# A change to a kernel

A Trainium2 kernel in Tile. Each change is traced through the code before it is run; then its result is given, and at the end why.

## The inputs

From the reference program:

~~~python
D_MODEL = 1024
BATCH = 1
SEQ = 1024
DEPTH = 2
D_MIX = D_MODEL
A_WIDTH = D_MIX // 2
A_GROUPS = 8
A_GDIM = A_WIDTH // A_GROUPS
CHUNK = 128
B_HEADS = 8
HEAD_DIM = (D_MIX - A_WIDTH) // B_HEADS
B_WIDTH = B_HEADS * HEAD_DIM
IDX_HEADS = 8
IDX_DIM = HEAD_DIM
TOPK_MAX = 256
Q_BLOCK = 128
ROPE_THETA = 10000.0
LN_EPS = 1e-5
ALPHA = (2.0 * DEPTH) ** 0.25
BETA = (8.0 * DEPTH) ** -0.25
SPLITS = (A_WIDTH, A_WIDTH, A_WIDTH, B_WIDTH, HEAD_DIM, HEAD_DIM, B_WIDTH,
          IDX_HEADS * IDX_DIM, IDX_DIM, IDX_HEADS)
D_IN = sum(SPLITS)
SPLIT_POINTS = tuple(int(p) for p in np.cumsum(SPLITS)[:-1])
kernel_name = "hymba_gmlp_dsa_deepnorm_adaln"
_drawn_inputs = setup_inputs
def setup_inputs(seed: int = 0) -> dict:
    key = jax.random.key(seed)
    ks = jax.random.split(key, 14)
    f32 = jnp.float32
    x = jax.random.normal(ks[0], (BATCH, SEQ, D_MODEL), f32)
    c = jax.random.normal(ks[1], (BATCH, D_MODEL), f32)
    offs = jax.random.randint(ks[2], (BATCH, 1), 0, 1024, dtype=jnp.int32)
    positions = (offs + jnp.arange(SEQ, dtype=jnp.int32)[None, :]).astype(jnp.int32)
    w_ada = 0.5 * D_MODEL ** -0.5 * jax.random.normal(ks[3], (DEPTH, D_MODEL, 3 * D_MODEL), f32)
    gate_one = jnp.concatenate([jnp.zeros((2 * D_MODEL,), f32), jnp.ones((D_MODEL,), f32)])
    b_ada = gate_one[None] + 0.02 * jax.random.normal(ks[4], (DEPTH, 3 * D_MODEL), f32)
    w_in = D_MODEL ** -0.5 * jax.random.normal(ks[5], (DEPTH, D_MODEL, D_IN), f32)
    v_norm_g = 1.0 + 0.02 * jax.random.normal(ks[6], (DEPTH, A_WIDTH), f32)
    v_norm_b = 0.02 * jax.random.normal(ks[7], (DEPTH, A_WIDTH), f32)
    w_spatial = CHUNK ** -0.5 * jax.random.normal(ks[8], (DEPTH, A_GROUPS, CHUNK, CHUNK), f32)
    b_spatial = 1.0 + 0.02 * jax.random.normal(ks[9], (DEPTH, A_GROUPS, CHUNK), f32)
    xavier = math.sqrt(2.0 / (D_MIX + D_MODEL))
    w_out = BETA * xavier * jax.random.normal(ks[10], (DEPTH, D_MIX, D_MODEL), f32)
    ln_g = 1.0 + 0.02 * jax.random.normal(ks[11], (DEPTH, D_MODEL), f32)
    ln_b = 0.02 * jax.random.normal(ks[12], (DEPTH, D_MODEL), f32)
    return {"x": x, "c": c, "positions": positions, "w_ada": w_ada, "b_ada": b_ada,
            "w_in": w_in, "v_norm_g": v_norm_g, "v_norm_b": v_norm_b,
            "w_spatial": w_spatial, "b_spatial": b_spatial, "w_out": w_out,
            "ln_g": ln_g, "ln_b": ln_b}
def setup_inputs(seed=0):
    import zlib
    import numpy as np
    out = dict(_drawn_inputs(seed))
    spreads = {}
    factors = {'v_norm_g': 26.204, 'v_norm_b': 27.34, 'b_spatial': 8.0}
    for name, (base, spread) in spreads.items():
        noise = np.random.default_rng([zlib.crc32(name.encode()), seed]).standard_normal(out[name].shape)
        drawn = base * np.exp(spread * noise) if base else spread * noise
        out[name] = __import__('jax').numpy.asarray(drawn.astype(out[name].dtype))
    for name, factor in factors.items():
        out[name] = (out[name] * factor).astype(out[name].dtype)
    return out
~~~

## The kernel

This version passes the check below.

~~~python
import math
from contextlib import ExitStack
import concourse.bass as bass
import concourse.tile as tile
from concourse import mybir
from concourse.masks import make_identity
F32 = mybir.dt.float32
F32R = mybir.dt.float32r
BF16 = mybir.dt.bfloat16
F16 = mybir.dt.float16
I32 = mybir.dt.int32
AF = mybir.ActivationFunctionType
ALU = mybir.AluOpType
PSUM = bass.MemoryType.PSUM
P = 128
D = 1024
S = 1024
DEPTH = 2
NK = D // P
NB = S // P
HALF = 512
TOP = 256
EPS = 1e-5
ALPHA = (2.0 * DEPTH) ** 0.25
SCALE = 64 ** -0.5
NEG = -3.0e38
MAGIC = 12582912.0
TWO_PI = 2.0 * math.pi
C_U, C_V, C_ZA, C_Q, C_K, C_ZB, C_QI, C_KI = 0, 512, 1024, 1536, 2048, 2176, 2688, 3200
D_IN = 3272
def two_pi_parts():
    parts, rest = [], TWO_PI
    for _ in range(4):
        e = math.floor(math.log2(rest)) - 7
        p = math.floor(rest / 2.0 ** e) * 2.0 ** e
        parts.append(p)
        rest -= p
    parts.append(rest)
    return parts
class Trunk:
    def __init__(self, ctx, tc, a):
        self.tc, self.nc, self.a = tc, tc.nc, a
        self.sb = ctx.enter_context(tc.tile_pool(name="sb", bufs=1))
        self.ps = ctx.enter_context(tc.tile_pool(name="ps", bufs=1, space=PSUM))
        self.cnt = 0
        self.bufs = dict(big=4, wraw=2, whi=2, wlo=2, p4=6, sc=2, row=2, q=2, g=12, ya=1, kd=2, vv=1,
                         gate=1, gb=2)
        self.pbufs = dict(acc=3, s=2, pt=2, o=1)
    def t(self, tag, shape, dt=F32, bufs=None):
        self.cnt += 1
        return self.sb.tile(shape, dt, tag=tag, bufs=bufs or self.bufs[tag], name=f"{tag}_{self.cnt}")
    def p(self, tag, shape=(P, 512), dt=F32):
        self.cnt += 1
        return self.ps.tile(list(shape), dt, tag=tag, bufs=self.pbufs[tag], name=f"p{tag}_{self.cnt}")
    def small(self, shape=(P, 8), dt=F32, tag="sm", bufs=24):
        self.cnt += 1
        return self.sb.tile(list(shape), dt, tag=tag, bufs=bufs, name=f"{tag}_{self.cnt}")
    def dram(self, name, shape, dt=F32):
        return self.tc.dram_tile(list(shape), dt, name=name)
    def copy(self, dst, src):
        self.nc.sync.dma_start(dst.bitcast(F32), src.bitcast(F32))
    def consts(self):
        nc, a = self.nc, self.a
        self.ident = self.t("ident", [P, P], bufs=1)
        make_identity(nc, self.ident)
        self.mask3 = self.t("mask3", [P, 3 * P], bufs=1)
        nc.gpsimd.memset(self.mask3[:, 0:2 * P], 0.0)
        nc.gpsimd.memset(self.mask3[:, 2 * P:], NEG)
        nc.gpsimd.affine_select(out=self.mask3[:, P:2 * P], in_=self.mask3[:, P:2 * P],
                                compare_op=ALU.is_ge, fill=NEG, base=0,
                                pattern=[[-1, P]], channel_multiplier=1)
        self.mhalf = self.t("mhalf", [P, 1], bufs=1)
        nc.gpsimd.memset(self.mhalf, -0.5)
        self.invf = self.t("invf", [P, 1], bufs=1)
        nc.sync.dma_start(self.invf, a["inv_freq"])
        cT = self.t("cT", [P, NK], bufs=1)
        nc.sync.dma_start(cT, a["c"].rearrange("o (k p) -> p (o k)", p=P), allow_slow_non_contiguous=True)
        self.cond = self.t("cond", [P, NK], bufs=1)
        nc.scalar.activation(self.cond, cT, AF.Silu)
        self.cs_dram = self.dram("cs_tab", [2, P, S])
        self.q_dram = [[self.dram(f"q{l}{w}", [4, 8, 32, S], F32R) for w in range(2)] for l in range(DEPTH)]
        self.zs_dram = [self.dram(f"zs{l}", [4, P, S]) for l in range(DEPTH)]
        self.r_dram = [self.dram(f"r{l}", [S, D]) for l in range(DEPTH)]
        self.x1_dram = self.dram("x1", [S, D])
    def rope_tables(self):
        nc, a = self.nc, self.a
        pi = self.t("p4", [P, S], I32)
        nc.sync.dma_start(pi, a["positions"].partition_broadcast(P) if len(a["positions"].shape) == 1
                          else a["positions"][0].partition_broadcast(P))
        ang = self.t("p4", [P, S])
        nc.vector.tensor_copy(ang, pi)
        nc.vector.tensor_scalar(ang, ang, self.invf[:, 0:1], None, op0=ALU.mult)
        kk = self.t("p4", [P, S])
        nc.vector.tensor_scalar(kk, ang, 1.0 / TWO_PI, MAGIC, op0=ALU.mult, op1=ALU.add)
        nc.vector.tensor_scalar(kk, kk, MAGIC, None, op0=ALU.subtract)
        for part in two_pi_parts():
            nc.vector.scalar_tensor_tensor(ang, kk, -part, ang, op0=ALU.mult, op1=ALU.add)
        nc.vector.tensor_scalar(ang, ang, 3.1415925, -3.1415925, op0=ALU.min, op1=ALU.max)
        self.sin = self.t("p4", [P, S])
        nc.scalar.activation(self.sin, ang, AF.Sin)
        half = self.t("p4", [P, S])
        nc.scalar.activation(half, ang, AF.Sin, scale=0.5)
        nc.vector.tensor_tensor(half, half, half, op=ALU.mult)
        self.cos = half
        nc.vector.tensor_scalar(self.cos, half, -2.0, 1.0, op0=ALU.mult, op1=ALU.add)
        nc.sync.dma_start(self.cs_dram[0], self.cos)
        nc.sync.dma_start(self.cs_dram[1], self.sin)
    def reload_tables(self):
        self.cos = self.t("p4", [P, S])
        self.nc.sync.dma_start(self.cos, self.cs_dram[0])
        self.sin = self.t("p4", [P, S])
        self.nc.sync.dma_start(self.sin, self.cs_dram[1])
    def ada(self, l, tags):
        nc, a = self.nc, self.a
        self.modT = self.small((P, 16), tag="modT", bufs=2)
        n = 0
        for grp in range(3):
            acc = [self.p("acc") for _ in range(2)]
            m = P if grp == 2 else 1
            b = self.t("gb", [m, D])
            src = a["b_ada"][l, grp * D:(grp + 1) * D]
            nc.sync.dma_start(b, src.partition_broadcast(m))
            for k in range(NK):
                tag = tags[n % len(tags)]
                n += 1
                w = self.t(tag, [P, D])
                nc.sync.dma_start(w, a["w_ada"][l, k * P:(k + 1) * P, grp * D:(grp + 1) * D])
                lhs = self.cond[:, k:k + 1]
                if m == P:
                    lhs = lhs.to_broadcast([P, P])
                for c in range(2):
                    nc.tensor.matmul(acc[c][:m], lhs, w[:, c * 512:(c + 1) * 512],
                                     start=(k == 0), stop=(k == NK - 1))
            if grp < 2:
                row = self.t("gate", [1, D])
                for c in range(2):
                    nc.vector.tensor_tensor(row[:, c * 512:(c + 1) * 512], acc[c][:1],
                                            b[:, c * 512:(c + 1) * 512], op=ALU.add)
                pt = self.p("pt")
                for j in range(NK):
                    nc.tensor.transpose(pt[:, j:j + 1], row[0:1, j * P:(j + 1) * P], self.ident[0:1, 0:1])
                nc.vector.tensor_scalar(self.modT[:, grp * NK:(grp + 1) * NK], pt[:, :NK],
                                        float(grp), None, op0=ALU.add)
            else:
                self.gate = self.t("gate", [P, D])
                for c in range(2):
                    nc.vector.tensor_tensor(self.gate[:, c * 512:(c + 1) * 512], acc[c],
                                            b[:, c * 512:(c + 1) * 512], op=ALU.add)
    def ln_stats(self, src, n=D):
        nc = self.nc
        ch = n // 512
        st = self.small((P, 2, 6), tag="bn", bufs=4)
        for c in range(ch):
            nc.vector.bn_stats(st[:, c, :], src[:, c * 512:(c + 1) * 512])
        mv = self.small((P, 2), tag="mv", bufs=4)
        nc.vector.bn_aggr(mv, st[:, :ch, :])
        rs = self.small((P, 1), tag="rs", bufs=4)
        nc.vector.tensor_scalar(rs, mv[:, 1:2], EPS, None, op0=ALU.add)
        nc.gpsimd.tensor_tensor(rs, rs, self.mhalf, op=ALU.pow)
        return mv, rs
    def norm(self, dst, src, mv, rs):
        self.nc.vector.tensor_scalar(dst, src, mv[:, 0:1], rs[:, 0:1], op0=ALU.subtract, op1=ALU.mult)
    def alloc_hT(self, half):
        self.hh[half] = self.t("big", [P, NK, HALF], F32R)
        self.hl[half] = self.t("big", [P, NK, HALF], F32R)
    def hT_block(self, b, xrow):
        nc = self.nc
        half, c0 = b // 4, (b % 4) * P
        if b % 4 == 0:
            self.alloc_hT(half)
        mv, rs = self.ln_stats(xrow)
        n = self.t("row", [P, D])
        self.norm(n, xrow, mv, rs)
        h = self.t("q", [P, NK, P])
        for kk in range(2):
            pt = self.p("pt")
            for k in range(4):
                kf = kk * 4 + k
                nc.tensor.transpose(pt[:, k * P:(k + 1) * P], n[:, kf * P:(kf + 1) * P], self.ident)
            for k in range(4):
                kf = kk * 4 + k
                nc.scalar.activation(h[:, kf, :], pt[:, k * P:(k + 1) * P], AF.Identity,
                                     bias=self.modT[:, kf:kf + 1], scale=self.modT[:, NK + kf:NK + kf + 1])
        hh, hl = self.hh[half][:, :, c0:c0 + P], self.hl[half][:, :, c0:c0 + P]
        nc.vector.tensor_copy(hh, h)
        nc.gpsimd.tensor_tensor(hl, h, hh.bitcast(F32), op=ALU.subtract)
    def split(self, hi, lo, src):
        self.nc.scalar.activation(hi, src, AF.Copy)
        self.nc.gpsimd.tensor_tensor(lo, src, hi.bitcast(F32), op=ALU.subtract)
    def load_pair(self, l, c0, rope):
        nc, w_in = self.nc, self.a["w_in"]
        hi = [self.t("whi", [P, NK, P], F32R) for _ in range(2)]
        lo = [self.t("wlo", [P, NK, P], F32R) for _ in range(2)]
        for kk in range(2):
            raw = self.t("wraw", [P, 4, 256])
            nc.sync.dma_start(raw, w_in[l, kk * 512:(kk + 1) * 512, c0:c0 + 256].rearrange("(k p) c -> p k c", p=P))
            for j in range(2):
                ks = slice(kk * 4, kk * 4 + 4)
                if rope:
                    rv = raw.rearrange("p k (h two d) -> p k h two d", h=4, two=2)[:, :, :, j, :]
                    self.split(hi[j][:, ks, :].rearrange("p k (h d) -> p k h d", h=4),
                               lo[j][:, ks, :].rearrange("p k (h d) -> p k h d", h=4), rv)
                else:
                    self.split(hi[j][:, ks, :], lo[j][:, ks, :], raw[:, :, j * P:(j + 1) * P])
        return hi, lo
    def load_kv(self, l):
        nc, w_in = self.nc, self.a["w_in"]
        hi = [self.t("whi", [P, NK, P], F32R) for _ in range(2)]
        lo = [self.t("wlo", [P, NK, P], F32R) for _ in range(2)]
        r1 = self.t("wraw", [P, NK, P])
        nc.sync.dma_start(r1, w_in[l, :, C_K:C_K + 128].rearrange("(k p) c -> p k c", p=P))
        r2 = self.t("wraw", [P, NK, 72])
        nc.sync.dma_start(r2, w_in[l, :, C_KI:C_KI + 72].rearrange("(k p) c -> p k c", p=P))
        for j, d0, d1, src in ((0, 0, 32, r1[:, :, 0:32]), (0, 32, 64, r2[:, :, 0:32]), (0, 64, 128, r1[:, :, 64:128]),
                               (1, 0, 32, r1[:, :, 32:64]), (1, 32, 64, r2[:, :, 32:64]), (1, 64, 72, r2[:, :, 64:72])):
            self.split(hi[j][:, :, d0:d1], lo[j][:, :, d0:d1], src)
        return hi, lo
    def project(self, hi, lo, half, m=P, t0=0, tn=HALF):
        nc = self.nc
        acc = self.p("acc")
        hh, hl = self.hh[half], self.hl[half]
        for k in range(NK):
            for i, (w, h) in enumerate(((hi, hh), (hi, hl), (lo, hh))):
                nc.tensor.matmul(acc[:m, :tn], w[:, k, :m], h[:, k, t0:t0 + tn],
                                 start=(k == 0 and i == 0), stop=(k == NK - 1 and i == 2))
        return acc
    def rope(self, pa, pb, m, t0, tn, T):
        nc = self.nc
        cos, sin = self.cos[:m, t0:t0 + tn], self.sin[:m, t0:t0 + tn]
        sa, sb_ = T(), T()
        nc.scalar.activation(sa[:m, :tn], pa[:m, :tn], AF.Copy)
        nc.scalar.activation(sb_[:m, :tn], pb[:m, :tn], AF.Copy)
        o1, t1, o2, t2 = T(), T(), T(), T()
        nc.vector.tensor_tensor(o1[:m, :tn], sa[:m, :tn], cos, op=ALU.mult)
        nc.vector.tensor_tensor(t1[:m, :tn], sb_[:m, :tn], sin, op=ALU.mult)
        nc.vector.tensor_tensor(o1[:m, :tn], o1[:m, :tn], t1[:m, :tn], op=ALU.subtract)
        nc.gpsimd.tensor_tensor(o2[:m, :tn], sb_[:m, :tn], cos, op=ALU.mult)
        nc.gpsimd.tensor_tensor(t2[:m, :tn], sa[:m, :tn], sin, op=ALU.mult)
        nc.gpsimd.tensor_tensor(o2[:m, :tn], o2[:m, :tn], t2[:m, :tn], op=ALU.add)
        return o1[:m, :tn], o2[:m, :tn]
    def G(self, dt=F32):
        return self.t("g", [P, 512], dt)
    def kv(self, l):
        nc = self.nc
        hi, lo = self.load_kv(l)
        self.KD = [self.t("kd", [P, S], F32R) for _ in range(2)]
        self.KI = [self.t("p4", [P, S], F32R) for _ in range(2)]
        self.V = self.t("vv", [P, NB, P], F32R)
        self.wi = self.small((P, NB, 8), tag="wi", bufs=2)
        for half in range(2):
            t0 = half * HALF
            pa = self.project(hi[0], lo[0], half)
            pb = self.project(hi[1], lo[1], half, m=72)
            vt = self.G()
            nc.scalar.activation(vt[64:128], pa[64:128], AF.Copy)
            wt = self.G()
            nc.scalar.activation(wt[64:72], pb[64:72], AF.Copy)
            o = self.rope(pa, pb, 64, t0, HALF, self.G)
            for hf in range(2):
                oh = self.G(F32R)[:64]
                nc.scalar.activation(oh, o[hf], AF.Copy)
                ol = self.G(F32R)[:64]
                nc.gpsimd.tensor_tensor(ol, o[hf], oh.bitcast(F32), op=ALU.subtract)
                for w, src in enumerate((oh, ol)):
                    for dup in range(2):
                        q0 = dup * 64 + hf * 32
                        self.copy(self.KD[w][q0:q0 + 32, t0:t0 + HALF], src[0:32])
                        self.copy(self.KI[w][q0:q0 + 32, t0:t0 + HALF], src[32:64])
            pt = self.p("pt")
            for b in range(4):
                nc.tensor.transpose(pt[:, b * 72:b * 72 + 64], vt[64:128, b * P:(b + 1) * P], self.ident[64:128, 64:128])
                nc.tensor.transpose(pt[:, b * 72 + 64:b * 72 + 72], wt[64:72, b * P:(b + 1) * P], self.ident[64:72, 64:72])
            pv = pt[:, :288].rearrange("p (b c) -> p b c", b=4)
            bs = slice(half * 4, half * 4 + 4)
            nc.scalar.activation(self.V[:, bs, 0:64], pv[:, :, 0:64], AF.Copy)
            nc.vector.tensor_tensor(self.V[:, bs, 64:128], pv[:, :, 0:64], self.V[:, bs, 0:64].bitcast(F32), op=ALU.subtract)
            nc.vector.tensor_scalar(self.wi[:, bs, :], pv[:, :, 64:72], float(8 ** -0.5), None, op0=ALU.mult)
    def queries(self, l, which, pair):
        nc = self.nc
        c0 = (C_Q, C_QI)[which] + pair * 256
        hi, lo = self.load_pair(l, c0, True)
        for half in range(2):
            h0, tn = (256, 256) if (which == 1 and half == 0) else (0, HALF)
            t0 = half * HALF + h0
            pa = self.project(hi[0], lo[0], half, t0=h0, tn=tn)
            pb = self.project(hi[1], lo[1], half, t0=h0, tn=tn)
            o = self.rope(pa, pb, P, t0, tn, self.G)
            for hf in range(2):
                oh = self.G(F32R)[:, :tn]
                nc.scalar.activation(oh, o[hf], AF.Copy)
                ol = self.G(F32R)[:, :tn]
                nc.gpsimd.tensor_tensor(ol, o[hf], oh.bitcast(F32), op=ALU.subtract)
                for w, src in enumerate((oh, ol)):
                    self.copy(
                        self.q_dram[l][which][w * 2 + hf, pair * 4:pair * 4 + 4, :, t0:t0 + tn].rearrange("h d t -> (h d) t"), src)
    def load_q(self, l, which, i):
        q = self.t("q", [P, 8, P], F32R)
        for s in range(4):
            self.copy(q[s * 32:(s + 1) * 32],
                                   self.q_dram[l][which][s, :, :, i * P:(i + 1) * P].rearrange("h d t -> d h t"))
        return q
    def v_path(self, l):
        nc, a = self.nc, self.a
        self.ya = self.t("ya", [P, 4, S])
        for pr in range(2):
            hi, lo = self.load_pair(l, C_V + pr * 256, False)
            for j in range(2):
                for half in range(2):
                    acc = self.project(hi[j], lo[j], half)
                    nc.scalar.activation(self.ya[:, pr * 2 + j, half * HALF:(half + 1) * HALF], acc, AF.Copy)
    def sgu(self, l):
        nc, a = self.nc, self.a
        raw = self.t("wraw", [P, 8, P])
        nc.sync.dma_start(raw, a["w_spatial"][l].rearrange("g t s -> t g s"))
        nc.gpsimd.affine_select(out=raw, in_=raw, compare_op=ALU.is_ge, fill=0.0, base=0,
                                pattern=[[0, 8], [-1, P]], channel_multiplier=1)
        wsp = self.t("p4", [P, 8, P])
        for hh in range(2):
            pt = self.p("pt")
            for g in range(4):
                nc.tensor.transpose(pt[:, g * P:(g + 1) * P], raw[:, hh * 4 + g, :], self.ident)
            nc.scalar.activation(wsp[:, hh * 4:hh * 4 + 4, :], pt.rearrange("p (g t) -> p g t", g=4), AF.Copy)
        vgb = self.t("p4", [P, 2, 512])
        nc.sync.dma_start(vgb[:, 0, :], a["v_norm_g"][l].partition_broadcast(P))
        nc.sync.dma_start(vgb[:, 1, :], a["v_norm_b"][l].partition_broadcast(P))
        bs = self.t("bs", [P, 4, P], bufs=1)
        for g in range(2):
            nc.sync.dma_start(bs[g * 64:(g + 1) * 64], a["b_spatial"][l].rearrange("(j g) t -> g j t", g=2)[g].partition_broadcast(64))
        for c in range(NB):
            cs = slice(c * P, (c + 1) * P)
            pt = self.p("pt")
            for j in range(4):
                nc.tensor.transpose(pt[:, j * P:(j + 1) * P], self.ya[:, j, cs], self.ident)
            mv, rs = self.ln_stats(pt, 512)
            vn = self.G()
            self.norm(vn, pt, mv, rs)
            nc.gpsimd.tensor_tensor(vn, vn, vgb[:, 0, :], op=ALU.mult)
            nc.gpsimd.tensor_tensor(vn, vn, vgb[:, 1, :], op=ALU.add)
            mx = self.p("pt")
            for g in range(8):
                nc.tensor.matmul(mx[(g % 2) * 64:(g % 2) * 64 + 64, (g // 2) * P:(g // 2) * P + P],
                                 vn[:, g * 64:(g + 1) * 64], wsp[:, g, :], start=True, stop=True)
            nc.vector.tensor_tensor(self.ya[:, :, cs], mx.rearrange("p (j t) -> p j t", j=4), bs, op=ALU.add)
    def u_za(self, l, which, pr):
        nc = self.nc
        hi, lo = self.load_pair(l, (C_U, C_ZA)[which] + pr * 256, False)
        for j in range(2):
            for half in range(2):
                acc = self.project(hi[j], lo[j], half)
                y = self.ya[:, pr * 2 + j, half * HALF:(half + 1) * HALF]
                if which == 0:
                    nc.vector.tensor_tensor(y, y, acc, op=ALU.mult)
                else:
                    g = self.G()
                    nc.scalar.activation(g, acc, AF.Silu)
                    nc.gpsimd.tensor_tensor(y, y, g, op=ALU.mult)
    def zb(self, l, pr):
        nc = self.nc
        hi, lo = self.load_pair(l, C_ZB + pr * 256, False)
        for j in range(2):
            for half in range(2):
                acc = self.project(hi[j], lo[j], half)
                g = self.G()
                nc.scalar.activation(g, acc, AF.Silu)
                nc.sync.dma_start(self.zs_dram[l][pr * 2 + j, :, half * HALF:(half + 1) * HALF], g)
    def chunks(self, i):
        n = max((i + 1) * P, 256)
        return [(0, n)] if n <= 512 else [(0, n // 2), (n // 2, n // 2)]
    def scores(self, l, i):
        nc = self.nc
        n = (i + 1) * P
        q = self.load_q(l, 1, i)
        sc = self.t("sc", [P, S])
        for c0, w in self.chunks(i):
            for h in range(8):
                pl = self.p("s")
                for x in range(2):
                    nc.tensor.matmul(pl[:, :w], q[:, h, :], self.KI[x][:, c0:c0 + w], start=(x == 0), stop=(x == 1))
                r = self.G()
                nc.scalar.activation(r[:, :w], pl[:, :w], AF.Relu, scale=SCALE)
                wsc = self.wi[:, i, h:h + 1]
                if h == 0:
                    nc.vector.tensor_scalar(sc[:, c0:c0 + w], r[:, :w], wsc, None, op0=ALU.mult)
                else:
                    nc.vector.scalar_tensor_tensor(sc[:, c0:c0 + w], r[:, :w], wsc, sc[:, c0:c0 + w], op0=ALU.mult, op1=ALU.add)
        nc.vector.tensor_tensor(sc[:, i * P:n], sc[:, i * P:n], self.mask3[:, P:2 * P], op=ALU.add)
        return sc
    def count(self, sc, n, thr, op):
        nc = self.nc
        j = self.t("g", [P, S], BF16)
        cnt = self.small((P, 1), tag="cnt", bufs=8)
        nc.vector.tensor_scalar(j[:, :n], sc[:, :n], thr, None, op0=op, op1=ALU.add, accum_out=cnt)
        return cnt
    def select(self, sc, i):
        nc = self.nc
        n = (i + 1) * P
        cnt = self.count(sc, n, 0.0, ALU.is_ge)
        m = self.small((P, 1), I32, tag="bi", bufs=24)
        nc.vector.tensor_scalar(m, cnt, float(TOP), -1.0, op0=ALU.is_lt, op1=ALU.mult)
        f = self.small((P, 1), I32, tag="bi", bufs=24)
        nc.vector.tensor_scalar(f, m, 1 << 30, None, op0=ALU.bitwise_xor)
        yield
        for b in range(30, -1, -1):
            cnt = self.count(sc, n, f.bitcast(F32), ALU.is_ge)
            dec = self.small((P, 1), I32, tag="bi", bufs=24)
            nc.vector.tensor_scalar(dec, cnt, float(TOP), float(1 << b), op0=ALU.is_lt, op1=ALU.mult)
            f2 = self.small((P, 1), I32, tag="bi", bufs=24)
            nc.vector.scalar_tensor_tensor(f2, f, (1 << b) >> 1, dec, op0=ALU.bitwise_xor, op1=ALU.bitwise_xor)
            f = f2
            yield
        thr = f.bitcast(F32)
        cge = self.count(sc, n, thr, ALU.is_ge)
        eq = self.t("g", [P, S], F16)
        ceq = self.small((P, 1), tag="cnt", bufs=8)
        nc.vector.tensor_scalar(eq[:, :n], sc[:, :n], thr, None, op0=ALU.is_equal, op1=ALU.add, accum_out=ceq)
        room = self.small((P, 1), tag="cnt", bufs=8)
        nc.vector.tensor_tensor(room, ceq, cge, op=ALU.subtract)
        nc.vector.tensor_scalar(room, room, float(TOP), None, op0=ALU.add)
        pre = self.t("g", [P, S], F16)
        nc.vector.tensor_tensor_scan(pre[:, :n], eq[:, :n], eq[:, :n], 0.0, op0=ALU.add, op1=ALU.max)
        nc.vector.scalar_tensor_tensor(eq[:, :n], pre[:, :n], room, eq[:, :n], op0=ALU.is_gt, op1=ALU.mult)
        nc.vector.scalar_tensor_tensor(sc[:, :n], sc[:, :n], thr, eq[:, :n], op0=ALU.is_lt, op1=ALU.max)
        nc.gpsimd.tensor_scalar(sc[:, :n], sc[:, :n], NEG, 0.0, op0=ALU.mult, op1=ALU.add)
        yield
    def attention(self, l, i, mask):
        nc = self.nc
        q = self.load_q(l, 0, i)
        zs = self.t("g", [P, 4, P])
        nc.sync.dma_start(zs, self.zs_dram[l][:, :, i * P:(i + 1) * P].rearrange("j p t -> p j t"))
        y = self.t("g", [P, 4, P])
        ch = self.chunks(i)
        n = ch[-1][0] + ch[-1][1]
        for g in range(2):
            pr = []
            for h in range(4):
                pm = self.t("p4", [P, S])
                mx = self.small((P, 2), tag="mx", bufs=8)
                for ci, (c0, w) in enumerate(ch):
                    ps = self.p("s")
                    for x in range(2):
                        nc.tensor.matmul(ps[:, :w], q[:, g * 4 + h, :], self.KD[x][:, c0:c0 + w], start=(x == 0), stop=(x == 1))
                    nc.vector.tensor_tensor_reduce(pm[:, c0:c0 + w], ps[:, :w], mask[:, c0:c0 + w], scale=1.0, scalar=NEG,
                                                   op0=ALU.add, op1=ALU.max, accum_out=mx[:, ci:ci + 1])
                nb = self.small((P, 1), tag="nb", bufs=8)
                nc.vector.tensor_scalar(nb, mx[:, 0:1], mx[:, len(ch) - 1:len(ch)], -SCALE, op0=ALU.max, op1=ALU.mult)
                den = self.small((P, 1), tag="den", bufs=8)
                nc.scalar.activation(pm[:, :n], pm[:, :n], AF.Exp, bias=nb, scale=SCALE, accum_out=den)
                rd = self.small((P, 1), tag="rd", bufs=8)
                nc.vector.reciprocal(rd, den)
                nc.gpsimd.tensor_scalar(pm[:, :n], pm[:, :n], rd, 0.0, op0=ALU.mult, op1=ALU.add)
                pr.append(pm)
                yield
            o = self.p("o")
            for kt in range(i + 1):
                pt = self.p("pt")
                for h in range(4):
                    nc.tensor.transpose(pt[:, h * P:(h + 1) * P], pr[h][:, kt * P:(kt + 1) * P], self.ident)
                ph = self.t("g", [P, 512], F32R)
                nc.scalar.activation(ph, pt, AF.Copy)
                pl = self.t("g", [P, 512], F32R)
                nc.vector.tensor_tensor(pl, pt, ph.bitcast(F32), op=ALU.subtract)
                nc.tensor.matmul(o, self.V[:, kt, :], ph, start=(kt == 0), stop=False)
                nc.tensor.matmul(o, self.V[:, kt, :], pl, start=False, stop=(kt == i))
                yield
            tmp = self.G()
            nc.scalar.activation(tmp[0:64], o[64:128], AF.Copy)
            ov = o.rearrange("p (j e t) -> p j e t", j=2, e=2)
            tv = tmp.rearrange("p (j e t) -> p j e t", j=2, e=2)
            for e in range(2):
                nc.vector.tensor_tensor(y[e * 64:e * 64 + 64, 2 * g:2 * g + 2, :], ov[0:64, :, e, :], tv[0:64, :, e, :], op=ALU.add)
            yield
        nc.vector.tensor_tensor(y, y, zs, op=ALU.mult)
        return y
    def load_wout(self, l, part):
        nc = self.nc
        hi = self.t("big", [P, 4, D], F32R)
        lo = self.t("big", [P, 4, D], F32R)
        for k in range(4):
            raw = self.t("wraw", [P, D])
            nc.sync.dma_start(raw, self.a["w_out"][l, part * 512 + k * P:part * 512 + (k + 1) * P, :])
            nc.gpsimd.tensor_tensor(raw, raw, self.gate, op=ALU.mult)
            self.split(hi[:, k, :], lo[:, k, :], raw)
        return hi, lo
    def out_mm(self, w, y, nh):
        nc = self.nc
        acc = self.p("acc")
        (wh, wl), (yh, yl) = w, y
        cs = slice(nh * 512, (nh + 1) * 512)
        for k in range(4):
            for i, (s, m) in enumerate(((yh, wh), (yh, wl), (yl, wh))):
                nc.tensor.matmul(acc, s[:, k, :], m[:, k, cs], start=(k == 0 and i == 0), stop=(k == 3 and i == 2))
        return acc
    def split_y(self, y):
        yh = self.t("g", [P, 4, P], F32R)
        yl = self.t("g", [P, 4, P], F32R)
        self.split(yh, yl, y)
        return yh, yl
    def out_top(self, l, i, w):
        nc = self.nc
        rows = slice(i * P, (i + 1) * P)
        x = self.t("row", [P, D])
        nc.sync.dma_start(x, self.xin[l][rows, :])
        y = self.split_y(self.ya[:, :, rows])
        for nh in range(2):
            acc = self.out_mm(w, y, nh)
            xs = x[:, nh * 512:(nh + 1) * 512]
            nc.vector.scalar_tensor_tensor(xs, xs, ALPHA, acc, op0=ALU.mult, op1=ALU.add)
        nc.sync.dma_start(self.r_dram[l][rows, :], x)
    def out_bottom(self, l, i, w, y):
        nc = self.nc
        rows = slice(i * P, (i + 1) * P)
        r = self.t("row", [P, D])
        nc.sync.dma_start(r, self.r_dram[l][rows, :])
        ys = self.split_y(y)
        for nh in range(2):
            acc = self.out_mm(w, ys, nh)
            rs_ = r[:, nh * 512:(nh + 1) * 512]
            nc.vector.tensor_tensor(rs_, rs_, acc, op=ALU.add)
        mv, rs = self.ln_stats(r)
        self.norm(r, r, mv, rs)
        nc.gpsimd.tensor_tensor(r, r, self.lg, op=ALU.mult)
        nc.gpsimd.tensor_tensor(r, r, self.lb, op=ALU.add)
        nc.sync.dma_start(self.xout[l][rows, :], r)
        return r
    def run(self, upto=None):
        nc, a = self.nc, self.a
        self.consts()
        self.rope_tables()
        self.xin = [a["x"][0], self.x1_dram]
        self.xout = [self.x1_dram, a["out"][0]]
        self.hh, self.hl = [None, None], [None, None]
        self.ada(0, ["wraw", "whi", "wlo", "p4"])
        for b in range(NB):
            x = self.t("row", [P, D])
            nc.sync.dma_start(x, self.xin[0][b * P:(b + 1) * P, :])
            self.hT_block(b, x)
        for l in range(DEPTH):
            if l:
                self.reload_tables()
            self.kv(l)
            for pair in range(2):
                self.queries(l, 1, pair)
            masks = {0: self.mask3[:, P:], 1: self.mask3}
            for i in range(2, NB):
                pass
            self.v_path(l)
            self.sgu(l)
            for pair in range(2):
                self.queries(l, 0, pair)
            for pr in range(2):
                self.u_za(l, 0, pr)
                self.u_za(l, 1, pr)
            for pr in range(2):
                self.zb(l, pr)
            wt = self.load_wout(l, 0)
            wb = self.load_wout(l, 1)
            self.lg = self.t("gb", [P, D])
            self.lb = self.t("gb", [P, D])
            nc.sync.dma_start(self.lg, a["ln_g"][l].partition_broadcast(P))
            nc.sync.dma_start(self.lb, a["ln_b"][l].partition_broadcast(P))
            for i in range(NB):
                self.out_top(l, i, wt)
            if l + 1 < DEPTH:
                self.ada(l + 1, ["wraw"])
                self.lg = self.t("gb", [P, D])
                self.lb = self.t("gb", [P, D])
                nc.sync.dma_start(self.lg, a["ln_g"][l].partition_broadcast(P))
                nc.sync.dma_start(self.lb, a["ln_b"][l].partition_broadcast(P))
            for i in range(NB):
                if i >= 2:
                    sc = self.scores(l, i)
                    for _ in self.select(sc, i):
                        pass
                    masks[i] = sc
                g = self.attention(l, i, masks[i])
                while True:
                    try:
                        next(g)
                    except StopIteration as e:
                        y = e.value
                        break
                r = self.out_bottom(l, i, wb, y)
                if l + 1 < DEPTH and i < 4:
                    self.hT_block(i, r)
            if l + 1 < DEPTH:
                for b in range(4, NB):
                    x = self.t("row", [P, D])
                    nc.sync.dma_start(x, self.xin[l + 1][b * P:(b + 1) * P, :])
                    self.hT_block(b, x)
def body(tc, **a):
    with ExitStack() as ctx:
        Trunk(ctx, tc, a).run()
_INS = ["x", "c", "positions", "w_ada", "b_ada", "w_in", "v_norm_g", "v_norm_b",
        "w_spatial", "b_spatial", "w_out", "ln_g", "ln_b"]
def kernel(**inputs):
    import numpy as np
    import concourse.bacc as bacc
    from concourse.bass_utils import run_bass_kernel_spmd
    nc = bacc.Bacc("TRN2", target_bir_lowering=False, num_devices=1)
    arrays, args = {}, {}
    f = (np.float64(10000.0) ** (-np.arange(0, 64, 2) / 64.0)).astype(np.float32)
    inputs = dict(inputs, inv_freq=np.tile(f, 4).reshape(P, 1))
    for name in _INS + ["inv_freq"]:
        arr = np.ascontiguousarray(inputs[name])
        arrays[f"in_{name}"] = arr
        args[name] = nc.dram_tensor(f"in_{name}", arr.shape, mybir.dt.from_np(arr.dtype), kind="ExternalInput").ap()
    args["out"] = nc.dram_tensor("out_0", (1, S, D), F32, kind="ExternalOutput").ap()
    with tile.TileContext(nc) as tc:
        body(tc, **args)
    r = run_bass_kernel_spmd(nc, [arrays], core_ids=[0])
    return r.results[0]["out_0"]
~~~

## The check

Each version is built for the chip and then run in the instruction-level simulator with its race detector on. The run must end, and the outputs must be finite and agree with the reference within bounds. A version can fail by a data race, a semaphore race, a deadlock, NaN or inf, wrong values, a read of memory that it has not written, or a refusal by the build. The simulator fills memory that was never written with NaN and refuses most reads of bytes that still belong to an earlier tile. Tile gives a tile its slot at its first write; tiles of one tag take their slots in the order in which the code first writes them, while other ready work may be reordered; a deadlock over slots is found when the kernel is built.

## Change 1, to the kernel above

~~~diff
--- before.py
+++ after.py
@@ -43,8 +43,7 @@
         self.sb = ctx.enter_context(tc.tile_pool(name="sb", bufs=1))
         self.ps = ctx.enter_context(tc.tile_pool(name="ps", bufs=1, space=PSUM))
         self.cnt = 0
-        self.bufs = dict(big=4, wraw=2, whi=2, wlo=2, p4=6, sc=2, row=2, q=2, g=12, ya=1, kd=2, vv=1,
-                         gate=1, gb=2)
+        self.bufs = dict(big=4, wraw=2, whi=2, wlo=2, p4=5, sc=2, row=2, q=2, g=12, ya=1, kd=2, vv=1, gb=2)
         self.pbufs = dict(acc=3, s=2, pt=2, o=1)
     def t(self, tag, shape, dt=F32, bufs=None):
         self.cnt += 1
@@ -81,6 +80,7 @@
         self.q_dram = [[self.dram(f"q{l}{w}", [4, 8, 32, S], F32R) for w in range(2)] for l in range(DEPTH)]
         self.zs_dram = [self.dram(f"zs{l}", [4, P, S]) for l in range(DEPTH)]
         self.r_dram = [self.dram(f"r{l}", [S, D]) for l in range(DEPTH)]
+        self.gate_dram = [self.dram(f"gate{l}", [1, D]) for l in range(DEPTH)]
         self.x1_dram = self.dram("x1", [S, D])
     def rope_tables(self):
         nc, a = self.nc, self.a
@@ -116,8 +116,8 @@
         n = 0
         for grp in range(3):
             acc = [self.p("acc") for _ in range(2)]
-            m = P if grp == 2 else 1
-            b = self.t("gb", [m, D])
+            m = 1
+            b = self.t("row", [m, D])
             src = a["b_ada"][l, grp * D:(grp + 1) * D]
             nc.sync.dma_start(b, src.partition_broadcast(m))
             for k in range(NK):
@@ -126,13 +126,11 @@
                 w = self.t(tag, [P, D])
                 nc.sync.dma_start(w, a["w_ada"][l, k * P:(k + 1) * P, grp * D:(grp + 1) * D])
                 lhs = self.cond[:, k:k + 1]
-                if m == P:
-                    lhs = lhs.to_broadcast([P, P])
                 for c in range(2):
                     nc.tensor.matmul(acc[c][:m], lhs, w[:, c * 512:(c + 1) * 512],
                                      start=(k == 0), stop=(k == NK - 1))
             if grp < 2:
-                row = self.t("gate", [1, D])
+                row = self.t("row", [1, D])
                 for c in range(2):
                     nc.vector.tensor_tensor(row[:, c * 512:(c + 1) * 512], acc[c][:1],
                                             b[:, c * 512:(c + 1) * 512], op=ALU.add)
@@ -142,10 +140,10 @@
                 nc.vector.tensor_scalar(self.modT[:, grp * NK:(grp + 1) * NK], pt[:, :NK],
                                         float(grp), None, op0=ALU.add)
             else:
-                self.gate = self.t("gate", [P, D])
                 for c in range(2):
-                    nc.vector.tensor_tensor(self.gate[:, c * 512:(c + 1) * 512], acc[c],
+                    nc.vector.tensor_tensor(b[:, c * 512:(c + 1) * 512], acc[c][:1],
                                             b[:, c * 512:(c + 1) * 512], op=ALU.add)
+                nc.sync.dma_start(self.gate_dram[l], b[0:1, :])
     def ln_stats(self, src, n=D):
         nc = self.nc
         ch = n // 512
@@ -244,7 +242,7 @@
         nc = self.nc
         hi, lo = self.load_kv(l)
         self.KD = [self.t("kd", [P, S], F32R) for _ in range(2)]
-        self.KI = [self.t("p4", [P, S], F32R) for _ in range(2)]
+        self.KI = [self.t("gb", [P, S], F32R) for _ in range(2)]
         self.V = self.t("vv", [P, NB, P], F32R)
         self.wi = self.small((P, NB, 8), tag="wi", bufs=2)
         for half in range(2):
@@ -370,7 +368,7 @@
         nc = self.nc
         n = (i + 1) * P
         q = self.load_q(l, 1, i)
-        sc = self.t("sc", [P, S])
+        sc = self.t(f"sc{i}", [P, n], bufs=1)
         for c0, w in self.chunks(i):
             for h in range(8):
                 pl = self.p("s")
@@ -422,63 +420,72 @@
         nc.vector.scalar_tensor_tensor(sc[:, :n], sc[:, :n], thr, eq[:, :n], op0=ALU.is_lt, op1=ALU.max)
         nc.gpsimd.tensor_scalar(sc[:, :n], sc[:, :n], NEG, 0.0, op0=ALU.mult, op1=ALU.add)
         yield
-    def attention(self, l, i, mask):
+    def att_begin(self, l, i, mask):
         nc = self.nc
         q = self.load_q(l, 0, i)
         zs = self.t("g", [P, 4, P])
         nc.sync.dma_start(zs, self.zs_dram[l][:, :, i * P:(i + 1) * P].rearrange("j p t -> p j t"))
         y = self.t("g", [P, 4, P])
+        return dict(i=i, mask=mask, q=q, zs=zs, y=y)
+    def att_soft(self, A, g):
+        nc = self.nc
+        i, mask, q = A["i"], A["mask"], A["q"]
         ch = self.chunks(i)
         n = ch[-1][0] + ch[-1][1]
-        for g in range(2):
-            pr = []
+        pr = []
+        for h in range(4):
+            pm = self.t("p4", [P, S])
+            mx = self.small((P, 2), tag="mx", bufs=8)
+            for ci, (c0, w) in enumerate(ch):
+                ps = self.p("s")
+                for x in range(2):
+                    nc.tensor.matmul(ps[:, :w], q[:, g * 4 + h, :], self.KD[x][:, c0:c0 + w], start=(x == 0), stop=(x == 1))
+                nc.vector.tensor_tensor_reduce(pm[:, c0:c0 + w], ps[:, :w], mask[:, c0:c0 + w], scale=1.0, scalar=NEG,
+                                               op0=ALU.add, op1=ALU.max, accum_out=mx[:, ci:ci + 1])
+            nb = self.small((P, 1), tag="nb", bufs=8)
+            nc.vector.tensor_scalar(nb, mx[:, 0:1], mx[:, len(ch) - 1:len(ch)], -SCALE, op0=ALU.max, op1=ALU.mult)
+            den = self.small((P, 1), tag="den", bufs=8)
+            nc.scalar.activation(pm[:, :n], pm[:, :n], AF.Exp, bias=nb, scale=SCALE, accum_out=den)
+            rd = self.small((P, 1), tag="rd", bufs=8)
+            nc.vector.reciprocal(rd, den)
+            nc.gpsimd.tensor_scalar(pm[:, :n], pm[:, :n], rd, 0.0, op0=ALU.mult, op1=ALU.add)
+            pr.append(pm)
+            yield
+        A[g] = pr
+    def att_pv(self, A, g):
+        nc = self.nc
+        i, y, pr = A["i"], A["y"], A[g]
+        o = self.p("o")
+        for kt in range(i + 1):
+            pt = self.p("pt")
             for h in range(4):
-                pm = self.t("p4", [P, S])
-                mx = self.small((P, 2), tag="mx", bufs=8)
-                for ci, (c0, w) in enumerate(ch):
-                    ps = self.p("s")
-                    for x in range(2):
-                        nc.tensor.matmul(ps[:, :w], q[:, g * 4 + h, :], self.KD[x][:, c0:c0 + w], start=(x == 0), stop=(x == 1))
-                    nc.vector.tensor_tensor_reduce(pm[:, c0:c0 + w], ps[:, :w], mask[:, c0:c0 + w], scale=1.0, scalar=NEG,
-                                                   op0=ALU.add, op1=ALU.max, accum_out=mx[:, ci:ci + 1])
-                nb = self.small((P, 1), tag="nb", bufs=8)
-                nc.vector.tensor_scalar(nb, mx[:, 0:1], mx[:, len(ch) - 1:len(ch)], -SCALE, op0=ALU.max, op1=ALU.mult)
-                den = self.small((P, 1), tag="den", bufs=8)
-                nc.scalar.activation(pm[:, :n], pm[:, :n], AF.Exp, bias=nb, scale=SCALE, accum_out=den)
-                rd = self.small((P, 1), tag="rd", bufs=8)
-                nc.vector.reciprocal(rd, den)
-                nc.gpsimd.tensor_scalar(pm[:, :n], pm[:, :n], rd, 0.0, op0=ALU.mult, op1=ALU.add)
-                pr.append(pm)
-                yield
-            o = self.p("o")
-            for kt in range(i + 1):
-                pt = self.p("pt")
-                for h in range(4):
-                    nc.tensor.transpose(pt[:, h * P:(h + 1) * P], pr[h][:, kt * P:(kt + 1) * P], self.ident)
-                ph = self.t("g", [P, 512], F32R)
-                nc.scalar.activation(ph, pt, AF.Copy)
-                pl = self.t("g", [P, 512], F32R)
-                nc.vector.tensor_tensor(pl, pt, ph.bitcast(F32), op=ALU.subtract)
-                nc.tensor.matmul(o, self.V[:, kt, :], ph, start=(kt == 0), stop=False)
-                nc.tensor.matmul(o, self.V[:, kt, :], pl, start=False, stop=(kt == i))
-                yield
-            tmp = self.G()
-            nc.scalar.activation(tmp[0:64], o[64:128], AF.Copy)
-            ov = o.rearrange("p (j e t) -> p j e t", j=2, e=2)
-            tv = tmp.rearrange("p (j e t) -> p j e t", j=2, e=2)
-            for e in range(2):
-                nc.vector.tensor_tensor(y[e * 64:e * 64 + 64, 2 * g:2 * g + 2, :], ov[0:64, :, e, :], tv[0:64, :, e, :], op=ALU.add)
+                nc.tensor.transpose(pt[:, h * P:(h + 1) * P], pr[h][:, kt * P:(kt + 1) * P], self.ident)
+            ph = self.G(F32R)
+            nc.scalar.activation(ph, pt, AF.Copy)
+            pl = self.G(F32R)
+            nc.vector.tensor_tensor(pl, pt, ph.bitcast(F32), op=ALU.subtract)
+            nc.tensor.matmul(o, self.V[:, kt, :], ph, start=(kt == 0), stop=False)
+            nc.tensor.matmul(o, self.V[:, kt, :], pl, start=False, stop=(kt == i))
             yield
-        nc.vector.tensor_tensor(y, y, zs, op=ALU.mult)
-        return y
+        tmp = self.G()
+        nc.scalar.activation(tmp[0:64], o[64:128], AF.Copy)
+        ov = o.rearrange("p (j e t) -> p j e t", j=2, e=2)
+        tv = tmp.rearrange("p (j e t) -> p j e t", j=2, e=2)
+        for e in range(2):
+            nc.vector.tensor_tensor(y[e * 64:e * 64 + 64, 2 * g:2 * g + 2, :], ov[0:64, :, e, :], tv[0:64, :, e, :], op=ALU.add)
+        if g == 1:
+            nc.vector.tensor_tensor(y, y, A["zs"], op=ALU.mult)
+        yield
     def load_wout(self, l, part):
         nc = self.nc
         hi = self.t("big", [P, 4, D], F32R)
         lo = self.t("big", [P, 4, D], F32R)
+        gate = self.t("row", [P, D])
+        nc.sync.dma_start(gate, self.gate_dram[l][0].partition_broadcast(P))
         for k in range(4):
             raw = self.t("wraw", [P, D])
             nc.sync.dma_start(raw, self.a["w_out"][l, part * 512 + k * P:part * 512 + (k + 1) * P, :])
-            nc.gpsimd.tensor_tensor(raw, raw, self.gate, op=ALU.mult)
+            nc.gpsimd.tensor_tensor(raw, raw, gate, op=ALU.mult)
             self.split(hi[:, k, :], lo[:, k, :], raw)
         return hi, lo
     def out_mm(self, w, y, nh):
@@ -535,58 +542,70 @@
             nc.sync.dma_start(x, self.xin[0][b * P:(b + 1) * P, :])
             self.hT_block(b, x)
         for l in range(DEPTH):
-            if l:
-                self.reload_tables()
-            self.kv(l)
-            for pair in range(2):
-                self.queries(l, 1, pair)
-            masks = {0: self.mask3[:, P:], 1: self.mask3}
-            for i in range(2, NB):
-                pass
-            self.v_path(l)
-            self.sgu(l)
-            for pair in range(2):
-                self.queries(l, 0, pair)
-            for pr in range(2):
-                self.u_za(l, 0, pr)
-                self.u_za(l, 1, pr)
-            for pr in range(2):
-                self.zb(l, pr)
-            wt = self.load_wout(l, 0)
-            wb = self.load_wout(l, 1)
-            self.lg = self.t("gb", [P, D])
-            self.lb = self.t("gb", [P, D])
-            nc.sync.dma_start(self.lg, a["ln_g"][l].partition_broadcast(P))
-            nc.sync.dma_start(self.lb, a["ln_b"][l].partition_broadcast(P))
-            for i in range(NB):
-                self.out_top(l, i, wt)
-            if l + 1 < DEPTH:
-                self.ada(l + 1, ["wraw"])
-                self.lg = self.t("gb", [P, D])
-                self.lb = self.t("gb", [P, D])
-                nc.sync.dma_start(self.lg, a["ln_g"][l].partition_broadcast(P))
-                nc.sync.dma_start(self.lb, a["ln_b"][l].partition_broadcast(P))
-            for i in range(NB):
-                if i >= 2:
-                    sc = self.scores(l, i)
-                    for _ in self.select(sc, i):
-                        pass
-                    masks[i] = sc
-                g = self.attention(l, i, masks[i])
-                while True:
-                    try:
-                        next(g)
-                    except StopIteration as e:
-                        y = e.value
-                        break
-                r = self.out_bottom(l, i, wb, y)
-                if l + 1 < DEPTH and i < 4:
-                    self.hT_block(i, r)
-            if l + 1 < DEPTH:
-                for b in range(4, NB):
-                    x = self.t("row", [P, D])
-                    nc.sync.dma_start(x, self.xin[l + 1][b * P:(b + 1) * P, :])
-                    self.hT_block(b, x)
+            self.layer(l)
+    def layer(self, l):
+        nc, a = self.nc, self.a
+        last = l + 1 == DEPTH
+        if l:
+            self.reload_tables()
+        self.kv(l)
+        for pair in range(2):
+            self.queries(l, 1, pair)
+        masks = {0: self.mask3[:, P:], 1: self.mask3}
+        for i in range(2, NB):
+            masks[i] = self.scores(l, i)
+        gens = [self.select(masks[i], i) for i in range(2, NB)]
+        def advance(steps):
+            for _ in range(steps):
+                for g in gens:
+                    next(g, None)
+        self.v_path(l)
+        advance(5)
+        self.sgu(l)
+        advance(4)
+        for pair in range(2):
+            self.queries(l, 0, pair)
+            advance(4)
+        for pr in range(2):
+            self.u_za(l, 0, pr)
+            advance(3)
+            self.u_za(l, 1, pr)
+            advance(3)
+        for pr in range(2):
+            self.zb(l, pr)
+            advance(4)
+        wt = self.load_wout(l, 0)
+        wb = self.load_wout(l, 1)
+        self.lg = self.t("gb", [P, D])
+        self.lb = self.t("gb", [P, D])
+        nc.sync.dma_start(self.lg, a["ln_g"][l].partition_broadcast(P))
+        nc.sync.dma_start(self.lb, a["ln_b"][l].partition_broadcast(P))
+        A = {}
+        run = lambda g: [None for _ in g]
+        pend = None
+        def post(i, A):
+            r = self.out_bottom(l, i, wb, A["y"])
+            if not last and i < 4:
+                self.hT_block(i, r)
+        for i in range(NB):
+            A = self.att_begin(l, i, masks[i])
+            for g in range(2):
+                run(self.att_soft(A, g))
+                if pend:
+                    run(self.att_pv(*pend))
+                    if pend[1] == 1:
+                        post(i - 1, pend[0])
+                pend = (A, g)
+            self.out_top(l, i, wt)
+        run(self.att_pv(*pend))
+        if not last:
+            self.ada(l + 1, ["wraw"])
+        post(NB - 1, pend[0])
+        if not last:
+            for b in range(4, NB):
+                x = self.t("row", [P, D])
+                nc.sync.dma_start(x, self.xin[l + 1][b * P:(b + 1) * P, :])
+                self.hT_block(b, x)
 def body(tc, **a):
     with ExitStack() as ctx:
         Trunk(ctx, tc, a).run()
~~~

### Trace

1. Hunks in order.
 - `bufs`: `p4` goes 6→5; the `gate` and `sc` defaults no longer matter (`gate` is dropped).
 - `consts`: adds DRAM `gate_dram[l]`, [1, D].
 - `ada`: `m = 1` always; bias and shift/scale rows move to tag `row`; the gate row goes to `gate_dram`.
 - `kv`: `KI` moves from `p4` to `gb`.
 - `scores`: one tile per block, tags `sc2`..`sc7`, `bufs=1`, width n.
 - `attention` becomes `att_begin`, `att_soft`, `att_pv`.
 - `load_wout`: a `row` tile reloads the gate by broadcast.
 - `run`/`layer`: scores for all blocks first, `select` interleaved with projections, softmax pipelined against PV, `out_top(l, i, wt)` moved inside the attention loop, `ada(l + 1)` moved after that loop.

2. Space. Does the SBUF sum still fit? The old large tags: big 65536, wraw 8192, whi 8192, wlo 8192, p4 24576, sc 8192, row 8192, q 8192, g 24576, ya 16384, kd 8192, vv 4096, gate 4096, gb 8192, which is 204800. Add ident 512, mask3 1536, bs 2048 and about 3328 of small tiles at 32-byte padding: 212224. The change adds 16896 − 8192 for the score tiles (4 × (384+512+640+768+896+1024) = 16896) and removes 4096 for p4 and 4096 for gate. Net +512, so 212736, against 208 KiB = 212992. It fits by 256 bytes by this sum; the Trainium skill's SBUF page gives the 208 KiB only as approximate.

3. Gate row. Who writes the bytes before `load_wout` reads them? `nc.sync.dma_start(self.gate_dram[l], b[0:1, :])` follows both halves' adds into `b`, and the broadcast load names the same DRAM tile. The add reads one PSUM operand and one SBUF operand, `acc[c][:1]` and `b`, both on partition 0. In `ada`, `b` and `row` take the two `row` slots and both end within the group. Closed.

4. `rope_tables` on five `p4` slots: `pi`, `ang`, `kk`, `sin`, `half` are exactly five. Later cos and sin stay and three remain; `sgu` takes `wsp` and `vgb`, four in all. Closed.

5. `KI` in `gb`: two tiles, two slots; last read in `scores`. `lg` and `lb` follow them in code order, after all scores. In layer 1 `KI` waits for layer 0's `lg`, `lb`, last read in `post(7)`. Closed.

6. `select` steps: one yield, 31 yields, one yield, so 33 resumptions finish the mask. The calls are 5 + 4 + 2·4 + 2·(3+3) + 2·4 = 37, so every mask is complete before `att_begin`. `bi` has 24 slots; a round over six generators first-writes 12, with six `f` carried over. `cnt` lifetimes, `j`, `eq` and `pre` stay inside one step. Closed.

7. `att_soft` ahead of `att_pv`. With five `p4` slots, soft(0,0) holds four `pm`; soft(0,1) gets one and its second `pm` needs a release by pv(0,0), later in the code. pv(0,0) uses tags `pt`, `o`, `g`; soft uses `s`, `p4` and small tags. No tag order puts pv behind soft there, so ready PV work can go ahead. This closes only while pv can obtain `pt`. That condition has to be kept in mind.

8. `big` slots. There are four. `wt = self.load_wout(l, 0)` and `wb = self.load_wout(l, 1)` take two each, after the four h tiles of layer 0 end with `zb`. `wb` is read until `post(7)`. `wt` is now read until `self.out_top(l, i, wt)` with i = 7, the loop's last line. Who else needs `big` during the loop? `post(0)` calls `self.hT_block(0, r)` in trip 1, and `if b % 4 == 0: self.alloc_hT(half)` makes new `hh` and `hl` in `big`. Their first write, `nc.vector.tensor_copy(hh, h)`, must wait for `wt` to be released, which needs out_top(7). Question: can out_top(1)..(7) run with that copy parked?

9. What the parked copy keeps. `h = self.t("q", [P, NK, P])` is in tag `q`, two slots, and is read by the blocked copy. First writes of `q` from the loop's start, in code order: q(0), q(1), h(0), q(2), h(1), q(3), h(2), ...
 - Trip 0: q(0); soft(0,0), soft(0,1), pv(0,0), out_top(0).
 - Trip 1: q(1); soft(1,0); pv(0,1); post(0): h(0) takes q(0)'s slot and stays. soft(1,1), pv(1,0), out_top(1) proceed; they need neither `big` nor a new `q`.
 - Trip 2: q(2) takes q(1)'s slot after soft(1,1). soft(2,0) fills four `pm`. pv(1,1), then post(1): hT_block(1) transposes n into two `pt` tiles, and the `nc.scalar.activation(h[:, kf, :], pt[...], ...)` needs a `q` slot for h(1). One slot is held by h(0), the other by q(2), read until soft(2,1).

10. Does soft(2,1) finish? It gets one `pm`; the next needs a `p4` slot, so pv(2,0) must release soft(2,0)'s tiles. pv(2,0) first-writes `pt` tiles after hT_block(1)'s. hT_block(1)'s first `pt` cannot be released, since its reader writes h(1), which has no slot, and its second `pt` (kk = 1) waits on the same tile. `pbufs` gives `pt=2`, so both are occupied. The cycle: h(1) waits for q(2)'s release, that waits for soft(2,1), that for a `p4` slot, that for pv(2,0), that for `pt`, that for h(1). The only other way out is h(0)'s slot, which waits for `hh`, hence `wt`, hence out_top(7).

11. Could out_top(2)..(7) overtake? Its `split_y` writes `g` tiles, and pv(2,0)'s `ph` and `pl` precede them in tag `g`, which is first-written in code order. So out_top(2) sits behind pv(2,0), and `wt` is never released. Even with more `pt`, h(0) and h(1) would fill both `q` slots and q(3) could not load, leaving out_top(3) behind pv(3,0). The cycle depends only on slots and code order, so reordering other ready work does not break it. Before the change all `out_top` calls preceded the loop, so `wt` was free for `hh`.

12. Modulation. `hT_block` in `post(0..3)` reads `self.modT`, but `self.ada(l + 1, ["wraw"])` now runs after the loop. Blocks 0 to 3 of layer 1 would be shifted and scaled with layer 0's vectors. That would be finite wrong values, but only in a kernel that runs to its end.

13. Weighing. Two faults stand: the slot cycle in layer 0's attention loop (steps 8 to 11), certain on every schedule and met at build, and the stale `modT` (step 12), seen only in outputs. The cycle comes first. The forecast is a deadlock over `big`, `q`, `pt` and `p4` slots, found when the kernel is built.

Verdict before the run: it deadlocks (chance of passing: 2 in 100).

### Result

The version deadlocked.

~~~text
DeadlockException: Deadlock detected!
Tile wraw_2243_7298 (needed by I-7299, InstDMACopy from kernel.py::127) is waiting for a slot of tag 'wraw' of pool 'sb' (bufs=2); all of that tag's slots are held by wraw_2241_7290, wraw_2242_7294.
Tile big_1524_4939 (needed by I-4970, InstTensorCopy from kernel.py::183) is waiting for a slot of tag 'big' of pool 'sb' (bufs=4); all of that tag's slots are held by big_1407_4601, big_1408_4602, big_1414_4625, big_1415_4626.
Tile ps_1640_5292 (needed by I-5293, InstMatmult from kernel.py::442) is waiting for a slot of tag 's' of pool 'ps' (bufs=2); all of that tag's slots are held by ps_1628_5266, ps_1634_5279.
Tile p4_1626_5264 (needed by I-5269, InstCustomDveAnt from kernel.py::443) is waiting for a slot of tag 'p4' of pool 'sb' (bufs=5); all of that tag's slots are held by p4_1573_5094, p4_1579_5107, p4_1585_5120, p4_1591_5133, p4_1620_5251.
Tile q_1617_5230 (needed by I-5236, InstActivation from kernel.py::180) is waiting for a slot of tag 'q' of pool 'sb' (bufs=2); all of that tag's slots are held by q_1530_4951, q_1570_5086.
Tile ppt_1645_5304 (needed by I-5305, InstMatmult from kernel.py::462) is waiting for a slot of tag 'pt' of pool 'ps' (bufs=2); all of that tag's slots are held by ppt_1618_5231, ppt_1619_5240.
If the tiles on a line above must be live at the same time, raise bufs= for their tag or give some of them another tag.
  line 627, in kernel: with tile.TileContext(nc) as tc:
~~~

## Trying a fix

Steps 8 to 11 found it: `big_1524_4939` (line 183) waits behind four holders, `q_1617_5230` (line 180) and `ppt_1645_5304` (line 462) behind two each. Blocks 0 to 3 can be normalised after the loop and `ada`; this also cures step 12 and keeps `out_top` inside.

~~~diff
--- before.py
+++ after.py
@@ -585,7 +585,5 @@
         pend = None
         def post(i, A):
-            r = self.out_bottom(l, i, wb, A["y"])
-            if not last and i < 4:
-                self.hT_block(i, r)
+            self.out_bottom(l, i, wb, A["y"])
         for i in range(NB):
             A = self.att_begin(l, i, masks[i])
@@ -603,5 +601,5 @@
         post(NB - 1, pend[0])
         if not last:
-            for b in range(4, NB):
+            for b in range(NB):
                 x = self.t("row", [P, D])
                 nc.sync.dma_start(x, self.xin[l + 1][b * P:(b + 1) * P, :])
~~~

Inside the loop `big` gets no new tile, `q` carries only query tiles and `pt` only PV work, so nothing parks on `wt`. Afterwards half 0 takes the slots of `wt`, half 1 those of `wb`, and every block reads the new `modT`. Blocks 0 to 3 now reload from `x1_dram`, as 4 to 7 did. The remaining risk is five `p4` slots under the pipelined softmax; space is unchanged, so a pass is likely. Chance of passing: 88 in 100.

The patched version passed the check.

The run confirms that the slot cycle is gone and that five `p4` slots carry the pipelined softmax. The patch cures the fault, which lay in the build; the patched program was run in the simulator only, not on a chip. It gives up the overlap of blocks 0 to 3's `hT_block` with attention, and their rows are loaded again from `x1_dram`. The stale `modT` was never shown alone, so that part of the cure rests on the code.

## Why change 1 failed

Tiles of one tag are first written in code order, as the check states, so a later tile of that tag cannot overtake a parked first write; and the parked instruction, which has not yet read its inputs, keeps their slots. Before the change all eight `out_top` calls, and `ada(l + 1)`, came before the loop: `wt` was free when `hh` needed `big`, and `modT` was the next layer's. The second rule: `hT_block` uses the `self.modT` bound when it is called.

On a chip. The build stops while the instructions are being ordered, so no program exists and nothing reaches a chip.

The trace in hindsight. Steps 8 to 11 decided it and hold: the message prints the holders that they name. The space sum of step 2 recounts to 212736 bytes, and the 33 resumptions against 37 calls of step 6 recount too. The `s` and `wraw` waits were not named in the trace. Step 12's stale `modT` is real in the code, but the build stopped first; the patched version has every `hT_block` of the next layer after `ada`, so no run shows that fault by itself.

To carry over. When work that is the last reader of a tile moves behind a first write of another tile of that tag, and that write can get no other slot, list what the parked write keeps live and check whether the moved work, with whatever stands before it in the tags that it uses, can still run without those slots.
